# A change to a kernel

A Trainium2 kernel in raw Bass. Each change is traced through the code before it is run; then its result is given, and at the end why.

## The inputs

From the reference program:

~~~python
D_MODEL = 2048
BATCH = 1
SEQ = 512
DEPTH = 2
N_EVEN = (DEPTH + 1) // 2
N_ODD = DEPTH // 2
RWKV_WIDTH = D_MODEL // 2
RWKV_HEAD = 64
RWKV_HEADS = RWKV_WIDTH // RWKV_HEAD
RWKV_LORA = 64
S5_WIDTH = D_MODEL // 2
S5_GROUP = 16
S5_GROUPS = S5_WIDTH // S5_GROUP
S5_STATE = 64
A_IN = 4 * RWKV_WIDTH + 2 * RWKV_LORA
B_IN = 2 * S5_WIDTH
EVEN_IN = A_IN + B_IN
EVEN_MIX = RWKV_WIDTH + S5_WIDTH
MLA_HEADS = 16
QK_NOPE = 128
QK_ROPE = 64
V_HEAD = 128
Q_LORA = 512
KV_LORA = 512
MLA_WIDTH = MLA_HEADS * V_HEAD
ODD_IN = Q_LORA + KV_LORA + QK_ROPE + MLA_WIDTH
ROPE_BASE = 10000.0
Q_BLOCK = 128
NORM_EPS = 1e-6
LNX_EPS = 64e-5
kernel_name = 'hybrid_rwkv7_s5_mla_trunk'
~~~

The reference program's inputs, by name, type and shape:

~~~text
x: float32 [1, 512, 2048]
c: float32 [1, 2048]
positions: int32 [1, 512]
ev_ada_w: float32 [1, 2048, 6144]
ev_ada_b: float32 [1, 6144]
ev_norm_pre: float32 [1, 2048]
ev_norm_post: float32 [1, 2048]
ev_w_in: float32 [1, 2048, 6272]
ev_mu: float32 [1, 4224]
ev_w0: float32 [1, 1024]
ev_w2: float32 [1, 64, 1024]
ev_a0: float32 [1, 1024]
ev_a2: float32 [1, 64, 1024]
ev_k_k: float32 [1, 1024]
ev_k_a: float32 [1, 1024]
ev_r_k: float32 [1, 1024]
ev_lnx_g: float32 [1, 1024]
ev_lnx_b: float32 [1, 1024]
ev_lam_re: float32 [1, 64, 64]
ev_lam_im: float32 [1, 64, 64]
ev_log_dt: float32 [1, 64]
ev_b_re: float32 [1, 64, 64, 16]
ev_b_im: float32 [1, 64, 64, 16]
ev_c_re: float32 [1, 64, 16, 64]
ev_c_im: float32 [1, 64, 16, 64]
ev_d: float32 [1, 1024]
ev_glu_w: float32 [1, 1024, 1024]
ev_glu_b: float32 [1, 1024]
ev_w_out: float32 [1, 2048, 2048]
od_ada_w: float32 [1, 2048, 6144]
od_ada_b: float32 [1, 6144]
od_norm_pre: float32 [1, 2048]
od_norm_post: float32 [1, 2048]
od_w_in: float32 [1, 2048, 3136]
od_q_norm: float32 [1, 512]
od_w_q_up: float32 [1, 512, 3072]
od_kv_norm: float32 [1, 512]
od_w_kv_up: float32 [1, 512, 4096]
od_w_out: float32 [1, 2048, 2048]
~~~

## The kernel

This version passes the check below. Parts that the changes do not touch are left out, as marked.

~~~python
import concourse.bass as bass
from concourse import mybir
from contextlib import ExitStack
import numpy as np
F32 = mybir.dt.float32
F32R = mybir.dt.float32r
ALU = mybir.AluOpType
ACT = mybir.ActivationFunctionType
AX = mybir.AxisListType
P = 128
D = 2048
L = 512
# ... lines 13 to 16 left out
HN = 64
CH = 64
NC = L // CH
LEVELS = 6
DECAY = float(np.exp(-0.5))
# ... lines 22 to 44 left out
VECTORS = (("c", 16), ("mu", 33), ("pre0", 16), ("ab0", 32), ("w0", 8), ("a0", 8),
           ("kk", 8), ("ka", 8), ("rk", 8), ("lnxg", 8), ("lnxb", 8), ("glub", 8),
# ... lines 47 to 51 left out
class Chain:
    def __init__(self, eng, sem):
        self.eng, self.sem, self.base, self.n = eng, sem, 0, 0
# ... lines 55 to 61 left out
    def enter(self, i, per, first=0):
        self.saved, self.per = self.base + self.n, per
        self.base, self.n = i * per + (self.saved - first * per), 0
# ... lines 65 to 86 left out
def rwkv_jobs():
# ... lines 88 to 93 left out
    for u in range(2):
        jobs.add(("bonus", u), "dve")
        for x in "bk":
            for c in range(0, NC, 2):
                jobs.add(("pairs", x, u, c), "dve")
        for x in "bkv":
            for c in range(0, NC, 4):
                jobs.add(("turn", x, u, c), "act")
    for n in range(LEVELS):
        for u in range(2):
            for c in range(0, NC, 4):
                jobs.add(("at", n, u, c), "dve")
        for u in range(2 if n else 0):
            for c in range(0, NC, 4):
# ... lines 108 to 110 left out
    for c in range(NC):
# ... lines 112 to 122 left out
def s5_count(turn, key, among=tuple(S5_JOBS)):
# ... lines 124 to 156 left out
def trunk(nc, A, out):
    ctx = ExitStack()
    with ctx:
# ... lines 160 to 163 left out
        def sb(name, shape, dt=F32):
            size = 4
            for n in shape[1:]:
                size *= n
            here = top[0]
            top[0] += (size + 31) // 32 * 32
            assert top[0] <= start + slab_bytes, (name, top[0] - start - slab_bytes)
            return nc.alloc_sbuf_tensor_at(name, shape, dt, offset=here)
        def sem(name):
            return ctx.enter_context(nc.semaphore(name))
# ... lines 174 to 199 left out
        res = [sb(f"res{s}", [P, 2, L]) for s in range(2)]
        ures = [sb(f"ures{s}", [P, TT, 256]) for s in range(2)]
        assert top[0] <= top1
        keep2 = keep + (D + L) * 4
        top[0] = top1
        post_b = sb("post_b", [P, D])
        acc = sb("acc", [P, 3, D])
        here = top[0]
        ztmp = sb("ztmp", [P, 2, L])
        top[0] = here
        diag1 = acc[:, 2, 0:TT * P].rearrange("p (t q) -> p t q", t=TT)
        ada2 = [sb(f"ada2_{s}", [P, D]) for s in range(2)]
        here = top[0]
        ada1 = [sb(f"ada1_{s}", [P, D]) for s in range(A_SLOTS)]
        top[0] = here
        zh = sb("zh", [P, KT, L], F32R)
        zl = sb("zl", [P, KT, L], F32R)
        top[0] = keep2
        blk1 = sb("blk1", [P, P])
        starts = sb("starts", [P, L])
        tri = sb("tri", [P, 3 * CH])
        corner = sb("corner", [P, LEVELS + 1, P])
        two = lambda name, shape: [sb(f"{name}{u}", shape) for u in range(2)]
        rkv = two("rkv", [P, 3, L])
        lora = two("lora", [P, 2, P])
        rwkv_gate = top[0]
        sg = two("sg", [P, L])
        rate = two("rate", [P, L])
        cum = two("cum", [P, L])
        grow = two("grow", [P, NC, CH + 1])
        bonus = two("bonus", [P, L])
        ra = two("ra", [P, NC, 3 * CH])
        wu = two("wu", [P, 2, P])
        state = two("state", [P, 2, P])
        b_t, k_t, v_t = two("b_t", [P, NC, P]), two("k_t", [P, NC, P]), two("v_t", [P, NC, P])
        here = top[0]
        shrink = two("shrink", [P, L])
        kn, sq, root = two("kn", [P, L]), two("sq", [P, L]), two("root", [P, L])
        kp, bv = two("kp", [P, L]), two("bv", [P, L])
        top[0] = here
        rb, rk = two("rb", [P, NC, 3 * CH]), two("rk_", [P, NC, 3 * CH])
        b_d, k_d, v_d = two("b_d", [P, NC, P]), two("k_d", [P, NC, P]), two("v_d", [P, NC, P])
        inv, at_inv, inv_t = b_d, k_d, v_d
        rj = rwkv_jobs()
        y_t = [k_t[u][:, 0:4, :].rearrange("p c s -> p (c s)") for u in range(2)]
        top[0] = keep2
        top[0] = keep2 + P * 4
        swap = sb("swap", [P, P])
        sign = sb("sign", [P, 2])
        expo = sb("expo", [P, NP])
        count = sb("count", [P, C8])
        lam = sb("lam", [P, 3, G])
        assert top[0] <= keep2 + (P + L) * 4
        top[0] = keep2 + (P + L) * 4
        bc = sb("bc", [P, 4, G, GP])
        top[0] += rwkv_gate - top[0] - 2 * P * 2 * 4
        d_row = sb("d_row", [GP, G, GP])
        zst = sb("zst", [P, GB, C8])
        assert top[0] == rwkv_gate + 2 * L * 4
        e1 = [sb(f"e1_{n}", [P, G]) for n in range(12)]
        pw_re, pw_im, pt1, pt2 = (sb(n, [P, NP, G]) for n in ("pw_re", "pw_im", "pt1", "pt2"))
        turn8, mag8 = sb("turn8", [P, G]), sb("mag8", [P, G])
        bb = [sb(f"bb{n}", [P, GB, GP]) for n in range(2)]
        t5f = sb("t5f", [P, GB, GP])
        turn5 = sb("turn5", [P, GB, C8])
        turn5_tmp = sb("turn5_tmp", [P, GB, C8])
        wvt = sb("wvt", [P, GB, T8, GP])
        wvt2 = sb("wvt2", [P, GB, T8 + 1, GP])
        ucm = sb("ucm", [C8, T8, P])
        ugm = sb("ugm", [C8, GB, P])
        cosc, sinc, decay8, uc = (two(n, [P, GB, C8]) for n in ("cosc", "sinc", "decay8", "uc"))
        wc = two("wc", [P, GB, (T8 + 1) * GP])
        wv, w3 = two("wv", [P, GB, P]), two("w3", [P, GB, P])
        kpad = [sb(f"kpad{n}", [GP, GB, 2 * P]) for n in range(2)]
        t5a, t5b = sb("t5a", [P, GB, C8]), sb("t5b", [P, GB, C8])
        vin, xst = sb("vin", [P, GB, C8]), sb("xst", [P, GB, C8])
        ycm = sb("ycm", [C8, T8, P])
# ... lines 277 to 302 left out
        qn, qp, key9 = ([sb(f"{n}{a}", [P, L]) for a in range(2)] for n in ("qn", "qp", "key"))
        v9 = sb("v9", [P, TT, 2 * P])
        assert top[0] <= keep + 80 * 1024
        top[0] = keep + 144 * 1024
        pt9 = [sb(f"pt9{n}", [P, L]) for n in range(2)]
        neg_tri = sb("neg_tri", [P, P])
        stat = sum_parts
        aj = attention_jobs()
        mix_tiles = y6[:, :, :].rearrange("p a (b t) -> p (a b) t", t=L)
        ps = [ctx.enter_context(nc.psum_tensor(f"ps{i}", [P, 512], F32)) for i in range(8)]
        def col(name, i, n=1):
            o = COLS[name][0]
            return cols[:, o + i:o + i + n]
        def rcol(name, i, j=0, step=1, rows=slice(0, P)):
            o, n = COLS[name]
            return cols[rows, o:o + n // step * step].rearrange("p (a b) -> p a b", b=step)[:, i, j:j + 1]
        raw_full = [sem(f"raw_full{s}") for s in range(2)]
        hi_ready, lo_ready, piece_used = sem("hi_ready"), sem("lo_ready"), sem("piece_used")
        phase_over = sem("phase_over")
        dve_chain, act_chain = sem("dve_chain"), sem("act_chain")
        cols_in, ident_in, x_in, gb_in, gp1_in = (sem(n) for n in (
            "cols_in", "ident_in", "x_in", "gb_in", "gp1_in"))
        consts_set, csilu_set = sem("consts_set"), sem("csilu_set")
        ada1_full = [sem(f"ada1_full{s}") for s in range(A_SLOTS)]
        ada2_full = [sem(f"ada2_full{s}") for s in range(2)]
        ada1_used, ada2_used = sem("ada1_used"), sem("ada2_used")
        acc_ready, mod_sums, mod_ready = sem("acc_ready"), sem("mod_sums"), sem("mod_ready")
        x_normed, x_turned, z_scaled = sem("x_normed"), sem("x_turned"), sem("z_scaled")
        z_ready, root_done = sem("z_ready"), sem("root_done")
        proj_out = sem("proj_out")
        mixed = sem("mixed")
        res_stored = [sem(f"res_stored{s}") for s in range(2)]
        u_stored = [sem(f"u_stored{s}") for s in range(2)]
# ... lines 336 to 342 stand in the diff
            "norm_root", "bonus_ready", "bonus_in", "operands", "v_blocks", "state_zero"))
        y_out, y_centred, y_squared = sem("y_out"), sem("y_centred"), sem("y_squared")
        y_ready, y_copied, y_normed, y_summed = (sem(n) for n in (
            "y_ready", "y_copied", "y_normed", "y_summed"))
        mix_stored = sem("mix_stored")
        s5_in, d_in, ucm_in, kpad_ready, u_grouped, zeros_set = (sem(n) for n in (
            "s5_in", "d_in", "ucm_in", "kpad_ready", "u_grouped", "zeros_set"))
        s_job, s_act = sem("s_job"), sem("s_act")
        s5_angle, s5_sine, s5_mag = sem("s5_angle"), sem("s5_sine"), sem("s5_mag")
        w_ready, x_ready, w3_in = sem("w_ready"), sem("x_ready"), [sem(f"w3_in{n}") for n in range(2)]
        gy_stored = sem("gy_stored")
        gy_in, sgt_in = ([sem(f"{n}{s}") for s in range(2)] for n in ("gy_in", "sgt_in"))
        gy_split, glu_out, glu_mixed = sem("gy_split"), sem("glu_out"), sem("glu_mixed")
        mix_in, mix_split, out_read, h_in, out_scaled, squares_summed = (sem(n) for n in (
            "mix_in", "mix_split", "out_read", "h_in", "out_scaled", "squares_summed"))
        h_ready, h_stored = sem("h_ready"), sem("h_stored")
        rope_in, angle, rope_sine = sem("rope_in"), sem("angle"), sem("rope_sine")
        in1_read, key_rotated, key_folded = (sem(n) for n in (
            "in1_read", "key_rotated", "key_folded"))
        c_squared, c_summed, c_root, c_hi, c_split = (sem(n) for n in (
            "c_squared", "c_summed", "c_root", "c_hi", "c_split"))
        a_job, a_act, a_dve = sem("a_job"), sem("a_act"), sem("a_dve")
        max_ready, probs_ready, o_ready, o_read = (sem(n) for n in (
            "max_ready", "probs_ready", "o_ready", "o_read"))
        block = ctx.enter_context(nc.Block())
        def load_piece(sp, k, n):
            s = n % 2
            if isinstance(k, int) and k == 0 and n < 2:
                pass
            else:
                sp.wait_ge(hi_ready, k * 2 + (n - 1))
                sp.wait_ge(lo_ready, k * 2 + (n - 1))
            sp.dma_start(raw[s][:, :], A["ws"][k + n // 2, s]).then_inc(raw_full[s], 16)
# ... lines 376 to 401 left out
        def _(sp):
# ... lines 403 to 415 left out
            sp.dma_start(gp[0][:, :], A["rows"][0].partition_broadcast(P)).then_inc(gb_in, 16)
            sp.dma_start(post_b[:, :], A["rows"][1].partition_broadcast(P)).then_inc(gb_in, 16)
            load_piece(sp, 0, 2)
            sp.wait_ge(phase_over, 3)
            sp.dma_start(gp[1][:, :], A["rows"][2].partition_broadcast(P)).then_inc(gp1_in, 16)
# ... lines 421 to 435 left out
            sp.dma_start(post_b[:, :], A["rows"][3].partition_broadcast(P)).then_inc(gb_in, 16)
# ... lines 437 to 443 left out
            def load_pair(k, u):
                sp.dma_start(rkv[u][:, :, :], of_pair[k, u, :, 0:3]).then_inc(pair_in[u], 16)
# ... lines 446 to 499 left out
            for h in range(2):
                half = slice(h * FT // 2, (h + 1) * FT // 2)
# ... lines 502 to 524 left out
                load_piece(sp, k, P_OUT0 + 3)
            store_h(h1_d, 0)
            sp.wait_ge(phase_over, 3 * 5)
            sp.dma_start(pos[:, :], A["pos"].partition_broadcast(P)).then_inc(rope_in, 16)
            sp.dma_start(rope_c[:, :], A["rope_c"]).then_inc(rope_in, 16)
            sp.dma_start(fold[:, :], A["fold"]).then_inc(rope_in, 16)
            sp.dma_start(neg_tri[:, :], A["neg_tri"]).then_inc(rope_in, 16)
            load_piece(sp, 0, P_IN1 + 2)
            with sp.Fori(0, 12) as k:
                load_piece(sp, k, P_IN1 + 3)
                load_piece(sp, k, P_IN1 + 4)
            with sp.Fori(0, 8) as k:
                load_piece(sp, k, P_UP + 2)
                load_piece(sp, k, P_UP + 3)
            for first, end in ((0, 2), (2, 7)):
                with sp.Fori(first, end) as k:
                    load_piece(sp, k, P_OUT1 + 2)
                    load_piece(sp, k, P_OUT1 + 3)
                if first == 0:
                    sp.wait_ge(mix_split, 2 * KT)
                    sp.dma_start(x6[:, :, :], h1_d.rearrange("(a p) d -> p a d", p=P)).then_inc(h_in, 16)
            store_h(out[0], 1)
            sp.wait_ge(h_stored, 32 * TT)
        @block.gpsimd
        def _(pool):
            pool.memset(ones[:, :], 1.0).then_inc(consts_set, 1)
            with pool.Fori(0, P_GLU // 2) as k:
                split_lo(pool, k, 0)
                split_lo(pool, k, 1)
            split_lo(pool, P_GLU // 2, 0)
            pool.wait_ge(phase_over, 6)
            for b in (v_d, b_d, k_d):
                for u in range(2):
                    pool.memset(b[u][:, :, :], 0.0).then_inc(blocks_zero, 1)
# ... lines 559 to 564 stand in the diff
                    pool.wait_ge(y_summed, k * 2 + (u + 1))
                    pool.wait_ge(sg_in[u], k * 16 + 16)
                    pool.tensor_tensor(sg[u][:, :], y_t[u], sg[u][:, :], ALU.mult).then_inc(y_ready, 1)
            pool.wait_ge(phase_over, 3 * 3)
            for zeros in (kpad[0][:, :, :], kpad[1][:, :, :], xst[:, :, 0:1]):
                pool.memset(zeros, 0.0).then_inc(zeros_set, 1)
            split_lo(pool, P_GLU // 2, 1)
            with pool.Fori(P_GLU // 2 + 1, N_PIECES // 2) as k:
                split_lo(pool, k, 0)
                split_lo(pool, k, 1)
        @block.scalar
        def _(act):
            ch = Chain(act, act_chain)
            act.wait_ge(cols_in, 16)
            act.activation(csilu[:, :], col("c", 0, 16), ACT.Silu).then_inc(csilu_set, 1)
            def norm_stage(layer, xt, ztmp, squares):
                if layer == 0:
                    act.wait_ge(x_in, 16)
                for t in range(TT):
                    if layer == 1:
                        act.wait_ge(h_ready, t + 1)
                    ch(act.activation(squares[t], xt[:, t, :], ACT.Square, accum_out=small[:, t:t + 1]))
                ch.wait()
                act.activation(small[:, 4:8], small[:, 0:4], ACT.Sqrt, bias=EPS,
                               scale=1.0 / D).then_inc(root_done, 1)
                if layer == 0:
                    split_hi(act, 0, 0)
                act.wait_ge(mod_ready, 3 * layer + 1)
                for k in range(KT):
                    act.wait_ge(x_turned, KT * layer + k + 1)
                    if k >= 2:
                        act.wait_ge(z_ready, KT * layer + k - 1)
                    act.activation(ztmp[:, k % 2, :], ps[2 + k % 2][:, :], ACT.Identity,
                                   bias=modc[layer][:, k:k + 1],
                                   scale=modc[layer][:, 16 + k:17 + k]).then_inc(z_scaled, 1)
# ... lines 600 to 622 left out
            with act.Fori(0, 6) as k:
                ch.enter(k, 2)
# ... lines 625 to 628 left out
            with act.Fori(6, 8) as k:
                ch.enter(k, 4, 6)
# ... lines 631 to 649 left out
            for k in range(8, 10):
                for u in range(2):
                    u_group(k, u, k == 8)
            for k in range(10, 12):
                for u in range(2):
                    if k * 4 + 2 * u + 4 < P_GLU:
                        split_hi(act, k * 2, 2 * u + 3)
                        split_hi(act, k * 2, 2 * u + 4)
                    act.wait_ge(piece_used, k * 4 + (2 * u + 3))
                    act.wait_ge(res_stored[u], 16 * (k - 2))
                    ch(act.activation(res[u][:, 0, :], ps[2 * u][:, :], ACT.Silu))
                    act.activation(res[u][:, 1, :], ps[2 * u + 1][:, :], ACT.Silu).then_inc(proj_out, 1)
                    ch.wait()
                    act.wait_ge(proj_out, k * 2 + (u + 3))
                    act.dma_start(sgate_d[(k - 10) * 2 + u].rearrange("j p t -> p j t"),
                                  res[u][:, :, :]).then_inc(res_stored[u], 16)
            over(act, 2)
            act.wait_ge(blocks_zero, 6)
            act.sem_inc(r_act, 1)
            with act.Fori(0, FT // 2) as k:
                ch.enter(k, 2)
                def job(key):
                    act.wait_ge(r_job, k * len(rj.jobs) + rj.number(key))
                    return ps[rj.bank(key)]
                for u in range(2):
                    act.wait_ge(pair_in[u], k * 32 + 32)
                    act.activation(sq[u][:, :], rkv[u][:, 1, :], ACT.Square,
                                   scale=rcol("kk", k, u, 2)).then_inc(key_squared, 1)
                for u in range(2):
                    b = job(("decay", u))
                    act.activation(cum[u][:, :], b[:, :], ACT.Sigmoid,
                                   bias=rcol("w0", k, u, 2)).then_inc(r_act, 1)
                    b = job(("rate", u))
# ... lines 683 to 702 stand in the diff
                        for c in range(0, NC, 4):
                            b = job(("turn", x, u, c))
                            act.activation(to[u][:, c:c + 4, :].rearrange("p c s -> p (c s)"),
                                           b[:, :], ACT.Copy).then_inc(r_act, 1)
                for u in range(2):
                    act.wait_ge(r_dve, k * rj.total("dve") + (1 + rj.copies(("bonus", u))))
                    act.activation(bonus[u][:, :], bonus[u][:, :], ACT.Identity,
                                   bias=rcol("lnxb", k, u, 2)).then_inc(bonus_ready, 1)
                for c in range(NC):
                    for n, x in enumerate("wu"):
                        for u in range(2):
                            b = job((x, c, u))
                            act.activation(wu[u][:, n, :], b[:, 0:P], ACT.Copy).then_inc(r_act, 1)
                for u in range(2):
                    act.wait_ge(y_centred, k * 2 + (u + 1))
                    act.activation(sq[u][:, :], y_t[u], ACT.Square).then_inc(y_squared, 1)
                for u in range(2):
                    b = job(("var", u))
                    act.activation(root[u][:, :], b[:, :], ACT.Sqrt, bias=LNX_EPS,
                                   scale=1.0 / HN).then_inc(r_act, 1)
                ch.leave(FT // 2)
            over(act, 3)
            act.wait_ge(y_ready, FT + 2)
            act.wait_ge(s5_in, 16 * 6)
            act.activation(e1[0][:, :], lam[:, 2, :], ACT.Exp).then_inc(s5_mag, 1)
            act.wait_ge(s5_angle, 1)
            act.activation(e1[3][:, :], e1[1][:, :], ACT.Exp).then_inc(s5_mag, 1)
            act.activation(pt1[:, :, :], pw_re[:, :, :], ACT.Exp).then_inc(s5_mag, 1)
            act.activation(mag8[:, :], mag8[:, :], ACT.Exp).then_inc(s5_mag, 1)
            act.activation(e1[4][:, :], e1[2][:, :], ACT.Sin, scale=SAFE_TURN).then_inc(s5_sine, 1)
            act.activation(e1[5][:, :], e1[2][:, :], ACT.Sin, scale=SAFE_TURN / 2).then_inc(s5_sine, 1)
            act.activation(pt2[:, :, :], pw_im[:, :, :], ACT.Sin, scale=SAFE_TURN / 2).then_inc(s5_sine, 1)
            act.wait_ge(s5_sine, 3)
            act.activation(pw_im[:, :, :], pw_im[:, :, :], ACT.Sin, scale=SAFE_TURN).then_inc(s5_sine, 1)
# ... lines 737 to 744 left out
            def sines(k, n):
                act.wait_ge(s5_angle, k * 2 + (n + 2))
                ch(act.activation(cosc[n][:, :, :], turn5[:, :, :], ACT.Sin, scale=SAFE_TURN / 2))
                act.activation(sinc[n][:, :, :], turn5[:, :, :], ACT.Sin, scale=SAFE_TURN)\
# ... lines 749 to 785 left out
            def act_turn(turn, b, f, g):
                if not isinstance(turn, int) and turn[1] == 0:
                    ch.enter(turn[0], 2, 1)
# ... lines 789 to 817 left out
            def out_stage(layer):
# ... lines 819 to 823 left out
                with act.Fori(0, turns) as k:
                    ch.enter(k, 6)
# ... lines 826 to 832 left out
                act.activation(small[:, 4:8], small[:, 0:4], ACT.Sqrt, bias=EPS,
                               scale=1.0 / D).then_inc(root_done, 1)
# ... lines 835 to 841 left out
            act.activation(r2[:, :], r1[:, :], ACT.Sin, scale=SAFE_TURN / 2).then_inc(rope_sine, 1)
            act.wait_ge(rope_sine, 1)
            act.activation(r1[:, :], r1[:, :], ACT.Sin, scale=SAFE_TURN).then_inc(rope_sine, 1)
# ... lines 845 to 850 left out
            with act.Fori(0, 2) as k:
                ch.enter(k, 2)
# ... lines 853 to 856 left out
            for first, end in ((0, 2), (2, 4)):
                with act.Fori(first, end) as k:
                    ch.enter(k, 2, first)
# ... lines 860 to 863 left out
                if first == 0:
                    act.wait_ge(c_summed, 1)
                    for n, to in enumerate((ktmp, rms_kv)):
                        act.activation(to[:, :], ps[4 + n][:, :], ACT.Sqrt, bias=EPS,
                                       scale=1.0 / 512).then_inc(c_root, 1)
# ... lines 869 to 873 left out
            with act.Fori(0, H // 2) as k:
# ... lines 875 to 881 left out
                for a in range(2):
                    for b in range(TT):
# ... lines 884 to 886 left out
                        act.activation(probs[a][:, b, 0:w], p[:, 0:w], ACT.Exp, scale=SCALE,
# ... lines 888 to 899 left out
        def _(pe):
# ... lines 901 to 987 left out
                if k == 10:
                    pe.wait_ge(mod_ready, 3)
                    column_sums(ps[4]).then_inc(mod_sums, 1)
            pe.wait_ge(proj_out, 2 + 24)
            over(pe, 2)
            with pe.Fori(0, FT // 2) as k:
                def has_read(*keys):
                    for who, count in (("dve", r_dve), ("act", r_act)):
                        counts = [1 + rj.copies(x) for x in keys if rj.engine(x) == who]
                        if counts:
                            pe.wait_ge(count, k * rj.total(who) + max(counts))
                def bank(key, *needs):
                    old = rj.before(key)
                    has_read(*needs, *([] if old is None else [old]))
                    return ps[rj.bank(key)]
                def mm(out_ap, a, b, start, stop):
                    return pe.matmul(out_ap, a, b, start=start, stop=stop)
                pe.wait_ge(r_act, k * rj.total("act") + 1)
                pe.wait_ge(r_dve, k * rj.total("dve") + 1)
                for u in range(2):
                    pe.wait_ge(pair_in[u], k * 32 + 32)
                    for n, x in enumerate(("decay", "rate")):
                        b = bank((x, u))
                        mm(b[:, :], lora[u][:, n, :], lo_in[:, :], True, True).then_inc(r_job, 1)
                for u in range(2):
                    b = bank(("norm", u))
                    pe.wait_ge(mask_in, 64)
                    pe.wait_ge(key_squared, k * 2 + (u + 1))
                    mm(b[:, :], blk1[:, :], sq[u][:, :], True, True).then_inc(r_job, 1)
                for u in range(2):
                    b = bank(("bonus", u))
                    pe.wait_ge(bonus_in, k * 2 + (u + 1))
                    mm(b[:, :], blk1[:, :], bonus[u][:, :], True, True).then_inc(r_job, 1)
# ... lines 1021 to 1027 stand in the diff
                            last.then_inc(r_job, 1)
                    for x, src in (("b", b_d), ("k", k_d), ("v", v_d)):
                        for c in range(0, NC, 4):
                            b = bank(("turn", x, u, c))
                            if x == "v":
                                pe.wait_ge(v_blocks, k * 4 + (2 * u + 2))
                            for i in range(4):
                                last = pe.transpose(b[:, i * P:(i + 1) * P],
                                                    src[u][:, c + i, :], ident[:, :])
                            last.then_inc(r_job, 1)
                for n in range(LEVELS):
                    for u in range(2):
                        for c in range(0, NC, 4):
                            b = bank(("at", n, u, c), ("pairs", "b", u, c + 2) if n == 0 else
                                     ("at", 0, u, c) if n == 1 else ("inv", n - 1, u, c))
                            for i in range(4):
                                if n == 0:
                                    last = pe.transpose(b[:, i * P:(i + 1) * P],
                                                        rb[u][:, c + i, CH:], ident[:, :])
                                else:
                                    last = mm(b[:, i * P:(i + 1) * P], rb[u][:, c + i, CH:],
                                              inv[u][:, c + i, :], True, True)
                            last.then_inc(r_job, 1)
                    for u in range(2 if n else 0):
                        for c in range(0, NC, 4):
                            for x in ("inv", "invT") if n < LEVELS - 1 else ("invT",):
                                b = bank((x, n, u, c), ("at", n, u, c),
                                         *([("invT", n - 1, u, c)] if n > 1 else []))
                                for i in range(4):
                                    t = inv_t[u][:, c + i, :]
                                    y = at_inv[u][:, c + i, :]
                                    last = mm(b[:, i * P:(i + 1) * P], *((t, y) if x == "inv" else (y, t)),
                                              True, True)
                                last.then_inc(r_job, 1)
                for c in range(NC):
                    old, new = c % 2, (c + 1) % 2
                    for u in range(2):
                        b = bank(("w", c, u), *([] if c else [("turn", "v", u, 4),
                                                              ("pairs", "k", u, 6)]))
                        mm(b[:, 0:P], rk[u][:, c, CH:], v_t[u][:, c, :], True, False)
# ... lines 1068 to 1071 left out
                        mm(b[:, 0:P], ra[u][:, c, CH:], state[u][:, old, :], False, True)\
# ... lines 1073 to 1084 left out
                    for u in range(2):
                        y = ps[6 + u][:, c * CH:(c + 1) * CH]
                        mm(y, state[u][:, old, :], ra[u][:, c, 0:CH], True, False)
                        mm(y, wu[u][:, 1, :], rb[u][:, c, 0:CH], False, False)
                        last = mm(y, v_t[u][:, c, :], rk[u][:, c, 0:CH], False, True)
                        if c == NC - 1:
# ... lines 1091 to 1095 left out
                for u in range(2):
                    b = bank(("var", u))
                    pe.wait_ge(y_squared, k * 2 + (u + 1))
                    mm(b[:, :], blk1[:, :], sq[u][:, :], True, True).then_inc(r_job, 1)
# ... lines 1100 to 1217 left out
            with pe.Fori(0, H // 2) as k:
                def read9(*keys):
                    for who, count in (("dve", a_dve), ("act", a_act)):
                        turn = aj.total(who)
                        counts = [turn + aj.copies(x) for x in keys if aj.engine(x) == who]
# ... lines 1223 to 1257 left out
                for a in range(2):
                    for b in range(TT):
                        w, q = (b + 1) * P, slice(b * P, (b + 1) * P)
# ... lines 1261 to 1309 left out
        def _(dve):
# ... lines 1311 to 1413 left out
            with dve.Fori(2, 8) as k:
                ch.enter(k, 6, 2)
# ... lines 1416 to 1419 left out
            with dve.Fori(8, 10) as k:
                for u in range(2):
                    add_ada2(k, u, 3)
            dve.wait_ge(ada2_used, 4 * KT)
            dve.sem_inc(acc_ready, 1)
            dve.wait_ge(mod_sums, 3)
            finish_gate(1)
            dve.sem_inc(mod_ready, 1)
            dve.wait_ge(mod_sums, 4)
            finish_columns(1, ps[4])
            dve.sem_inc(mod_ready, 1)
            over(dve, 2)
            for u in range(2):
                ch(dve.memset(ra[u][:, :, :], 0.0))
                ch(dve.memset(grow[u][:, :, 0:1], 1.0))
            ch.wait()
            dve.wait_ge(blocks_zero, 6)
            dve.wait_ge(mask_in, 64)
            def rwkv_turn(k):
                def read(key):
                    dve.wait_ge(r_job, k * len(rj.jobs) + rj.number(key))
                    return ps[rj.bank(key)]
                chunks = lambda ap: ap.rearrange("p (c t) -> p c t", c=NC)
                for u in range(2):
                    dve.memset(state[u][:, 0, :], 0.0).then_inc(state_zero, 1)
                dve.wait_ge(y_normed, k * 2 + 2)
                for u in range(2):
                    b = read(("norm", u))
                    ch(dve.tensor_scalar(root[u][:, :], b[:, :], 1e-24, None, ALU.max))
                    ch.wait()
                    dve.sem_inc(norm_max, 1)
                    dve.sem_inc(r_dve, 1)
                for u in range(2):
# ... lines 1453 to 1460 stand in the diff
                    ch(dve.reciprocal(root[u][:, :], root[u][:, :]))
                    ch(dve.tensor_scalar(bv[u][:, :], rate[u][:, :], -1.0, rcol("ka", k, u, 2),
                                         ALU.add, ALU.mult))
                    ch.wait()
                    ch(dve.scalar_tensor_tensor(kn[u][:, :], key, rcol("kk", k, u, 2),
                                                root[u][:, :], ALU.mult, ALU.mult))
                    ch(dve.scalar_tensor_tensor(kp[u][:, :], bv[u][:, :], 1.0, key,
                                                ALU.add, ALU.mult))
                    ch.wait()
                    ch(dve.scalar_tensor_tensor(bonus[u][:, :], r, rcol("rk", k, u, 2),
                                                kp[u][:, :], ALU.mult, ALU.mult))
# ... lines 1472 to 1477 stand in the diff
                    for h in range(2):
                        rows, blk = slice(64 * h, 64 * h + 64), slice(64 * h, 64 * h + 64)
                        ch(dve.scalar_tensor_tensor(
                            ra[u][rows, :, CH + 64 * h:CH + 64 * h + 64], chunks(kn[u][rows, :]),
# ... lines 1482 to 1492 stand in the diff
                    for x, to in (("b", rb), ("k", rk)):
                        for c in range(0, NC, 2):
                            b = read(("pairs", x, u, c))
                            dve.tensor_tensor(
# ... lines 1497 to 1502 stand in the diff
                    for c in range(0, NC, 4):
                        b = read(("at", 0, u, c))
                        over_4 = lambda m: m.unsqueeze(1).broadcast_to((P, 4, P))
                        t, t_t = inv[u][:, c:c + 4, :], inv_t[u][:, c:c + 4, :]
                        ch(dve.tensor_tensor(t, quad(b), over_4(corner[:, 0, :]), ALU.mult))
                        ch(dve.tensor_tensor(t_t, rb[u][:, c:c + 4, CH:], over_4(corner[:, LEVELS, :]),
                                             ALU.mult))
                        ch.wait()
                        ch(dve.tensor_tensor(t, t, eye, ALU.add))
                        ch(dve.tensor_tensor(t_t, t_t, eye, ALU.add))
                        ch.wait()
                        dve.sem_inc(r_dve, 1)
                for n in range(1, LEVELS):
                    for u in range(2):
                        for c in range(0, NC, 4):
                            b = read(("at", n, u, c))
                            dve.tensor_tensor(
                                at_inv[u][:, c:c + 4, :], quad(b),
                                corner[:, n, :].unsqueeze(1).broadcast_to((P, 4, P)), ALU.mult)\
                               .then_inc(r_dve, 1)
                    for u in range(2):
                        for c in range(0, NC, 4):
                            for x, to in (("inv", inv), ("invT", inv_t)) if n < LEVELS - 1 else \
                                    (("invT", inv_t),):
                                b = read((x, n, u, c))
                                t = to[u][:, c:c + 4, :]
                                dve.tensor_tensor(t, quad(b), t, ALU.add).then_inc(r_dve, 1)
                for c in range(NC):
                    for u in range(2):
                        b = read(("s", c, u))
                        dve.tensor_scalar(state[u][:, (c + 1) % 2, :], b[:, 0:P],
                                          grow[u][:, c, CH:], None, ALU.mult).then_inc(r_dve, 1)
                for u in range(2):
                    dve.wait_ge(y_out, k * 2 + (u + 1))
                    dve.tensor_copy(y_t[u], ps[6 + u][:, :]).then_inc(y_copied, 1)
                for u in range(2):
                    b = read(("mean", u))
                    ch(dve.scalar_tensor_tensor(y_t[u], b[:, :], -1.0 / HN, y_t[u],
                                                ALU.mult, ALU.add))
                    ch.wait()
                    dve.sem_inc(r_dve, 1)
                    dve.sem_inc(y_centred, 1)
                for u in range(2):
                    y = y_t[u]
                    dve.wait_ge(r_act, k * rj.total("act") + 1 + rj.copies(("var", u)))
                    ch(dve.reciprocal(root[u][:, :], root[u][:, :]))
                    ch.wait()
                    dve.scalar_tensor_tensor(y, y, rcol("lnxg", k, u, 2), root[u][:, :],
                                             ALU.mult, ALU.mult).then_inc(y_normed, 1)
# ... lines 1552 to 1558 stand in the diff
            def do(ins):
                ch(ins)
                ch.wait()
            def tt(o, a, b, op):
                do(dve.tensor_tensor(o, a, b, op))
            def ts(o, a, s1, op0, s2=None, op1=ALU.bypass):
                do(dve.tensor_scalar(o, a, s1, s2, op0, op1))
            def fraction(x, tmp):
                ts(tmp, x, MAGIC, ALU.add)
                ts(tmp, tmp, -MAGIC, ALU.add)
                tt(x, x, tmp, ALU.subtract)
            def to_turns(x, tmp):
                ts(tmp, x, 1.0 / TURN, ALU.mult, MAGIC, ALU.add)
                ts(tmp, tmp, -MAGIC, ALU.add)
                do(dve.scalar_tensor_tensor(x, tmp, -TURN_A, x, ALU.mult, ALU.add))
                do(dve.scalar_tensor_tensor(x, tmp, -TURN_B, x, ALU.mult, ALU.add))
                ts(x, x, 1.0 / TURN, ALU.mult, 0.5, ALU.min)
                ts(x, x, -0.5, ALU.max)
            e = [x[:, :] for x in e1]
            lam_re, lam_im = lam[:, 0, :], lam[:, 1, :]
            over_g = lambda ap: ap.unsqueeze(1).broadcast_to((P, NP, G))
            powers = expo[:, :].unsqueeze(2).broadcast_to((P, NP, G))
            dve.wait_ge(y_ready, FT + 2)
            dve.wait_ge(s5_in, 16 * 6)
            dve.wait_ge(s5_mag, 1)
            tt(e[1], lam_re, e[0], ALU.mult)
            tt(e[2], lam_im, e[0], ALU.mult)
            to_turns(e[2], e[6])
            tt(pw_re[:, :, :], over_g(e[1]), powers, ALU.mult)
            tt(pw_im[:, :, :], over_g(e[2]), powers, ALU.mult)
            fraction(pw_im[:, :, :], pt2[:, :, :])
            ts(mag8[:, :], e[1], float(T8), ALU.mult)
            ts(turn8[:, :], e[2], float(T8), ALU.mult)
            fraction(turn8[:, :], e[6])
# ... lines 1593 to 1627 left out
            def tables(turn, k, n):
# ... lines 1629 to 1639 left out
                def outer(o, first, powers_n, one, two):
# ... lines 1641 to 1645 left out
                    one, two = (ap.unsqueeze(2).broadcast_to(shape) for ap in (one, two))
                    ch(dve.tensor_tensor(o, pr, one, ALU.mult))
                    ch(dve.tensor_tensor(wvt2[:, :, 0:m, :], pi, two, ALU.mult))
# ... lines 1649 to 1693 left out
            def dve_turn(turn, b, f, g):
                if not isinstance(turn, int) and turn[1] == 0:
                    ch.enter(turn[0], 2 * 30, 1)
# ... lines 1697 to 1740 left out
            def finish_layer(layer):
                dve.wait_ge(mix_split, KT * (layer + 1))
                with dve.Fori(0, 4) as k:
                    ch.enter(k, 8)
# ... lines 1745 to 1839 left out
            with dve.Fori(0, FT // 2) as k:
                ch.enter(k, 26)
                attention_turn(k, True)
                ch.leave(FT // 2)
            with dve.Fori(FT // 2, H // 2) as k:
                ch.enter(k, 24, FT // 2)
# ... lines 1846 to 1852 left out
def arrange(i):
    f = lambda n: np.ascontiguousarray(i[n])
    def groups(w, rows, width):
        n = w.shape[1] // width
        w = w.reshape(rows // P, P, n, width).transpose(2, 1, 0, 3)
        return w.reshape(-1, P, rows // P * width)
# ... lines 1859 to 1884 left out
    vec = {"c": f("c")[0], "mu": f("ev_mu")[0], "pre0": f("ev_norm_pre")[0],
           "ab0": f("ev_ada_b")[0, :2 * D], "w0": f("ev_w0")[0], "a0": f("ev_a0")[0],
           "kk": f("ev_k_k")[0], "ka": f("ev_k_a")[0], "rk": f("ev_r_k")[0],
# ... lines 1888 to 1891 left out
    return {
# ... lines 1893 to 1895 left out
        "rows": np.stack([f("ev_ada_b")[0, 2 * D:], f("ev_norm_post")[0],
# ... lines 1897 to 1906 left out
def lora_and_masks(f):
# ... lines 1908 to 1911 left out
    head, t = i // CH, i % CH
    tri = np.concatenate([t[:, None] <= np.arange(CH)[None],
# ... lines 1914 to 1917 left out
    return {"lora": lora, "tri": tri.astype(np.float32), "corner": corner.astype(np.float32),
            "blk1": (head[:, None] == head[None]).astype(np.float32),
            "starts": np.tile((np.arange(L) % CH != 0).astype(np.float32), (P, 1))}
# ... lines 1921 to 1947 left out
~~~

## The check

Each version is built for the chip and then run in the instruction-level simulator with its race detector on. The run must end, and the outputs must be finite and agree with the reference within bounds. A version can fail by a data race, a semaphore race, a deadlock, NaN or inf, wrong values, a read of memory that it has not written, or a refusal by the build. The simulator fills memory that was never written with NaN and refuses most reads of bytes that still belong to an earlier tile.

## Change 1, to the kernel above

~~~diff
--- before.py
+++ after.py
@@ -336,7 +336,7 @@
         mask_in = sem("mask_in")
         pair_in, sg_in = ([sem(f"{n}{u}") for u in range(2)] for n in ("pair_in", "sg_in"))
         r_job, r_dve, r_act = sem("r_job"), sem("r_dve"), sem("r_act")
-        blocks_zero = sem("blocks_zero")
+        blocks_zero, keys_decayed = sem("blocks_zero"), sem("keys_decayed")
         key_squared, cum_done, exp_done, norm_max = (sem(n) for n in (
             "key_squared", "cum_done", "exp_done", "norm_max"))
         norm_root, bonus_ready, bonus_in, operands, v_blocks, state_zero = (sem(n) for n in (
@@ -559,6 +559,15 @@
             pool.sem_inc(y_ready, 2)
             with pool.Fori(0, FT // 2) as k:
                 for u in range(2):
+                    pool.wait_ge(exp_done, k * 2 + (u + 1))
+                    pool.wait_ge(bonus_in, k * 2 + (u + 1))
+                    for h in range(2):
+                        rows, blk = slice(64 * h, 64 * h + 64), slice(64 * h, 64 * h + 64)
+                        pool.tensor_tensor(
+                            k_d[u][rows, :, blk], kp[u][rows, :].rearrange("p (c t) -> p c t", c=NC),
+                            shrink[u][rows, :].rearrange("p (c t) -> p c t", c=NC), ALU.mult)\
+                            .then_inc(keys_decayed, 1)
+                for u in range(2):
                     pool.wait_ge(bonus_ready, k * 2 + (u + 1))
                     pool.wait_ge(y_normed, k * 2 + (u + 3))
                     pool.tensor_tensor(y_t[u], y_t[u], bonus[u][:, :], ALU.add).then_inc(y_summed, 1)
@@ -683,20 +692,20 @@
                     act.activation(rate[u][:, :], b[:, :], ACT.Sigmoid,
                                    bias=rcol("a0", k, u, 2)).then_inc(r_act, 1)
                 for u in range(2):
+                    act.wait_ge(norm_max, k * 2 + (u + 1))
+                    act.activation(root[u][:, :], root[u][:, :], ACT.Sqrt).then_inc(norm_root, 1)
+                for u in range(2):
+                    act.wait_ge(cum_done, k * 2 + (u + 1))
+                    ch(act.activation(grow[u][:, :, 1:], cum[u][:, :].rearrange(
+                        "p (c t) -> p c t", c=NC), ACT.Exp, scale=-DECAY))
+                    act.activation(shrink[u][:, :], cum[u][:, :], ACT.Exp, scale=DECAY)\
+                       .then_inc(exp_done, 1)
+                for u in range(2):
                     for h in range(2):
                         act.activation(
                             v_d[u][64 * h:64 * h + 64, :, 64 * h:64 * h + 64],
                             rkv[u][64 * h:64 * h + 64, 2, :].rearrange("p (c t) -> p c t", c=NC),
                             ACT.Copy).then_inc(v_blocks, 1)
-                for u in range(2):
-                    act.wait_ge(norm_max, k * 2 + (u + 1))
-                    act.activation(root[u][:, :], root[u][:, :], ACT.Sqrt).then_inc(norm_root, 1)
-                for u in range(2):
-                    act.wait_ge(cum_done, k * 2 + (u + 1))
-                    ch(act.activation(grow[u][:, :, 1:], cum[u][:, :].rearrange(
-                        "p (c t) -> p c t", c=NC), ACT.Exp, scale=-DECAY))
-                    act.activation(shrink[u][:, :], cum[u][:, :], ACT.Exp, scale=DECAY)\
-                       .then_inc(exp_done, 1)
                 act.wait_ge(y_ready, k * 2 + 2)
                 for u in range(2):
                     for x, to in (("b", b_t), ("k", k_t), ("v", v_t)):
@@ -1021,7 +1030,10 @@
                     for x, src in (("b", b_d), ("k", k_d)):
                         for c in range(0, NC, 2):
                             b = bank(("pairs", x, u, c))
-                            pe.wait_ge(operands, k * 2 + (u + 1))
+                            if x == "b":
+                                pe.wait_ge(operands, k * 2 + (u + 1))
+                            else:
+                                pe.wait_ge(keys_decayed, k * 4 + (2 * u + 2))
                             for i in range(2):
                                 last = mm(b[:, i * 192:i * 192 + 192], src[u][:, c + i, :],
                                           ra[u][:, c + i, :], True, True)
@@ -1453,8 +1465,8 @@
                     dve.wait_ge(r_act, k * rj.total("act") + 1 + rj.copies(("decay", u)))
                     dve.tensor_tensor_scan(cum[u][:, :], starts[:, :], cum[u][:, :], 0.0,
                                            ALU.mult, ALU.add).then_inc(cum_done, 1)
-                for u in range(2):
-                    r, key, v = (rkv[u][:, n, :] for n in range(3))
+                def keys(u):
+                    r, key = (rkv[u][:, n, :] for n in range(2))
                     dve.wait_ge(y_ready, k * 2 + 2)
                     dve.wait_ge(norm_root, k * 2 + (u + 1))
                     dve.wait_ge(r_act, k * rj.total("act") + 1 + rj.copies(("rate", u)))
@@ -1472,6 +1484,7 @@
                     ch(dve.tensor_tensor(bv[u][:, :], kn[u][:, :], rate[u][:, :], ALU.mult))
                     ch.wait()
                     dve.sem_inc(bonus_in, 1)
+                def decayed(u):
                     dve.wait_ge(exp_done, k * 2 + (u + 1))
                     ch(dve.tensor_tensor(ra[u][:, :, 0:CH], chunks(rkv[u][:, 0, :]),
                                          grow[u][:, :, 1:], ALU.mult))
@@ -1482,11 +1495,9 @@
                             -1.0, grow[u][rows, :, 0:CH], ALU.mult, ALU.mult))
                         ch(dve.tensor_tensor(b_d[u][rows, :, blk], chunks(bv[u][rows, :]),
                                              chunks(shrink[u][rows, :]), ALU.mult))
-                        ch(dve.tensor_tensor(k_d[u][rows, :, blk], chunks(kp[u][rows, :]),
-                                             chunks(shrink[u][rows, :]), ALU.mult))
                     ch.wait()
                     dve.sem_inc(operands, 1)
-                for u in range(2):
+                def take_pairs(u):
                     b = read(("bonus", u))
                     dve.tensor_tensor(bonus[u][:, :], b[:, :], rkv[u][:, 2, :], ALU.mult)\
                        .then_inc(r_dve, 1)
@@ -1497,6 +1508,12 @@
                                 to[u][:, c:c + 2, :], b[:, 0:384].rearrange("p (c s) -> p c s", c=2),
                                 tri[:, :].unsqueeze(1).broadcast_to((P, 2, 3 * CH)), ALU.mult)\
                                .then_inc(r_dve, 1)
+                keys(0)
+                decayed(0)
+                keys(1)
+                decayed(1)
+                take_pairs(0)
+                take_pairs(1)
                 quad = lambda b: b[:, :].rearrange("p (c s) -> p c s", c=4)
                 eye = ident[:, :].unsqueeze(1).broadcast_to((P, 4, P))
                 for u in range(2):
@@ -1552,7 +1569,7 @@
             dve.sem_inc(r_dve, 1)
             dve.sem_inc(y_normed, 2)
             with dve.Fori(0, FT // 2) as k:
-                ch.enter(k, 48)
+                ch.enter(k, 44)
                 rwkv_turn(k)
                 ch.leave(FT // 2)
             over(dve, 3)
~~~

### Trace

1. The diff, in order.
 - New semaphore `keys_decayed`.
 - Pool turn head: two half-partition `tensor_tensor` per u, reading `kp[u]` and `shrink[u]`, writing `k_d[u]` diagonal blocks, each adding 1 to `keys_decayed`.
 - ACT: the `v_d` copies move behind `norm_root` and the `grow`/`shrink` exponentials.
 - PE: pairs "b" wait `operands`; pairs "k" wait `keys_decayed`.
 - DVE: loops become `keys`, `decayed`, `take_pairs`, called 0, 0, 1, 1, 0, 1; the `k_d` products go; `v` is dropped.
 - `ch.enter(k, 48)` becomes 44.

2. Chain count. The removed `ch(dve.tensor_tensor(k_d...` ran for h in 0,1 and u in 0,1, which is 4 links. 48 - 4 = 44, and no other `ch` call is added or lost. The constant agrees.

3. Semaphore values. Pool adds 2 per u, so 4 per turn. PE waits `k * 4 + (2 * u + 2)`: at k=0 that is 2 and 4; at k=2, 10 and 12; at k=3, 14 and 16. Only Pool increments, in u order with the same instruction kind, and each wait equals the full count through that u. A wait for 2 is met by the two u=0 products or by later ones only if a core finished those first; Pool instructions complete on all eight cores, and each core takes them in order. The counts match.

4. Deadlock? Pool at turn k waits `exp_done` and `bonus_in` for u=0. `exp_done` needs `cum_done` from DVE; `bonus_in` comes from `keys(0)`, which waits `norm_root` from ACT and `y_ready` k*2+2. At k=0 the initial `pool.sem_inc(y_ready, 2)` supplies 2; at k=1 the value 4 comes from Pool's own previous tail. `keys(1)` waits only on ACT, PE and the previous turn too. `decayed(0)` waits `exp_done`, which ACT gives before `v_d` now. No wait leads back to a later Pool step.

5. Operand legality. Pool touches `kp`, `shrink`, `k_d`, all SBUF; each operand starts at partition 0 or 64. The shapes are [64, 8, 64] on each side: `kp` 512 columns split by NC=8, `k_d` 8 chunks by 64. The engine is allowed to do this, and PSUM is not touched.

6. Who writes the new inputs? `shrink[u]` comes from ACT with `.then_inc(exp_done, 1)`, and Pool waits that. `kp[u]` comes from DVE before a `ch.wait()`, and `dve.sem_inc(bonus_in, 1)` follows it after another. Pool's waits cover both reads. The off-diagonal zeros of `k_d` come from Pool's memset at k=0, ahead of `blocks_zero`, which DVE waited before its loop.

7. Does Pool at turn 1 overwrite `k_d` while the old turn uses it? `inv, at_inv, inv_t = b_d, k_d, v_d`, so `k_d` is `at_inv`. DVE read the level jobs through `read((x, n, u, c))` in turn 0, hence PE had finished with `at_inv`, and `bonus_in` of turn 1 comes later on DVE. The wait closes this.

8. ACT reorder. `v_d` moves later than before, so the previous turn's `inv_t` readers are further behind. Its reader, the "turn v" transposes, waits `v_blocks` k*4+(2u+2), still incremented the same number of times. `grow` and `shrink` keep their `cum_done` wait. This closes.

9. Overlays of the buffers Pool now reads. The code sets `here = top[0]`, allocates `shrink`, `kn, sq, root`, `kp, bv`, then resets `top[0] = here` and allocates `rb, rk`. In bytes per partition from `here`: shrink0 0–2048, shrink1 2048–4096, kn0 4096–6144, kn1 to 8192, sq0 and sq1 to 12288, root0 and root1 to 16384, kp0 16384–18432, kp1 to 20480, bv0 and bv1 to 24576. An `rb` is 8 × 192 × 4 = 6144, so rb0 is 0–6144, rb1 6144–12288, rk0 12288–18432, rk1 18432–24576. Thus rb0 is laid over shrink0, shrink1 and kn0; rk0 over root and kp0; rk1 over kp1 and bv.

10. Does something hold DVE's write of rk back until Pool has read kp? `take_pairs(0)` for "k" uses `read(("pairs", "k", 0, c))`. PE issues that job after `keys_decayed` reaches 2, so Pool's u=0 products are complete and kp0 is free. For rk1, `keys_decayed` 4 protects kp1. These close.

11. Does something hold DVE's write of rb0 back until Pool has read shrink0 and shrink1? In `take_pairs(0)` the first write is `to[u][:, c:c + 2, :]` with `to` = rb, u=0, c=0: bytes 0–1536, inside shrink0. Its only wait is `read(("pairs", "b", 0, 0))`. PE's path to that job is `bank(...)`, which waits only `r_dve` and `r_act`, then `operands` k*2+1. The `keys_decayed` wait stands in the `else` branch, used only by "k". The preceding bonus jobs wait `bonus_in`, which Pool does not signal. DVE itself has no `keys_decayed` wait, and ACT's earlier steps have none either.

12. By hand at k=0: DVE signals `bonus_in` 1, runs `decayed(0)` (`operands` 1), `keys(1)` (`bonus_in` 2), then `decayed(1)`. Pool starts the u=1 products only after `bonus_in` 2. DVE then does five products in `decayed(1)`, the bonus product, and rb0 at c=0, 2, 4, 6. c=2 writes 1536–3072 and c=4 writes 3072–4608, both in shrink1. Pool's reads of `shrink[1][rows, :]` are ordered only before `keys_decayed` 3 and 4, which nobody has waited for yet: PE reaches the wait for 4 in the u=1 pairs "k", after all u=0 pairs. PE's wait for 2 before pairs "k" of u=0 also comes after the pairs "b" whose results DVE writes over shrink0. The same missing edge exists at k=2 and k=3.

13. Was this safe before? DVE itself read `shrink[u]` in both trips and closed with `ch.wait()` before any pair was taken. Removing those products to Pool removed that order. The skill page on the architecture says engines are independent and synchronize only through semaphores, so DVE's later position proves nothing about Pool.

14. Weighing. Counts, deadlock, operands, `kp` and `k_d` hold. The Pool reads of `shrink[0]` and `shrink[1]` against DVE's rb0 writes over the same bytes have no edge on any schedule, from the first turn. Values may even come out right if Pool finishes early, so the race report should come first.

Verdict before the run: it fails with a data race (chance of passing: 5 in 100).

### Result

The version failed with a data race.

~~~text
RaceCondition: Single-core race (core 0)
WRITE(rb0_129) without proper synchronization with prior op READ(shrink0_117) which is Pool instruction #85, but this WRITE is only synchronized with Pool instructions through #84.
Prior Instruction I-922 :  PL TensorTensor wait:S[bonus_in]>=R[Pool_tmp_918] out=[dt.float32@k_d0_135_set:[[1024, 64], [128, 8], [1, 64]]] in=[dt.float32@kp0_125_set:[[512, 64], [1, 512]], dt.float32@shrink0_117_set:[[512, 64], [1, 512]]] op=AluOpType.mult  update:S[keys_decayed]++1
Current Instruction I-8121 : DVE TensorTensor wait:S[r_job]>=R[DVE_tmp_8118] out=[dt.float32@rb0_129_set:[[1536, 128], [1, 384]]] in=[dt.float32@ps1_set:[[512, 128], [1, 384]], dt.float32@tri_89_set:[[192, 128], [0, 2], [1, 192]]] op=AluOpType.mult  update:S[r_dve]++1
~~~

## Trying a fix

Steps 11 and 12 found it: Pool #85 (I-922) reads `shrink0_117`, and DVE I-8121, writing `rb0_129`, is synchronized only through #84. DVE must wait for all four products before `take_pairs(0)`, since rb0 covers both shrink tiles; one wait also guards the next turn's `shrink` and `kp`.

~~~diff
--- before.py
+++ after.py
@@ -1513,4 +1513,5 @@
                 keys(1)
                 decayed(1)
+                dve.wait_ge(keys_decayed, k * 4 + 4)
                 take_pairs(0)
                 take_pairs(1)
~~~

Pool adds four per turn, so `k * 4 + 4` covers every read of `shrink` and `kp` before any rb or rk write. Pool's two conditions for u=1 are met by `keys(1)` and by ACT, both before this wait, so no cycle arises, and the 44 chain links stay. The remaining risk is the later `v_d` copies: a reload of `rkv` on a left-out line may likely have leaned on their old place. A pass is favoured. Chance of passing: 82 in 100.

The patched version passed the check.

The pass confirms that a DVE wait for all four Pool products closes the reported race and that the count and the order of waits hold in the check; the patched version was not run on a chip. The patch cures the fault and keeps the products on Pool. It orders somewhat more than the bytes require: the bonus product and rb0 at c=0 now also wait for the u=1 products, though the former needs neither wait and the latter only u=0. The forecast's worry about `rkv` was a guess at left-out lines, and no failure bore it out.

## Why change 1 failed

Overlaid SBUF bytes need an edge from the last reader to the next writer. The overlay comes from `top[0] = here`, which gives the bytes of `shrink` to `rb`; in change 1 no wait puts Pool's reads of `shrink` before DVE's writes of `rb0`.

In the first kernel DVE made all four `k_d` products of a turn itself and closed them with `ch.wait()` before either set of pairs.

A chip is exposed too: the Trainium skill's architecture page says engines synchronize only through semaphores and that unsynced access to the same memory is a real hazard. Whether DVE actually overtakes Pool there is not run.

The trace in hindsight. Step 11 decided it, with step 9's byte map: the [1, 384] output in the message fits the 1536 bytes of two chunks.

Step 12 is false in "both in shrink1". With `shrink1` at 2048–4096, c=2 (1536–3072) also covers the last 512 bytes of `shrink0`, and c=4 (3072–4608) runs 512 bytes into `kn0`. Step 11 is loose in "the first write": `take_pairs(0)` first writes `bonus[u]`, and the write to `rb` comes next; the missing edge is the same.

The message shows the race over `shrink0`. The `shrink1` overlap named in step 12 is not in the message but follows from the code. The patched version keeps that layout, so its wait before `take_pairs(0)` has to count the u=1 products as well: a wait for `k * 4 + 2` there would leave `shrink1` open.

To carry over. When a read moves to another engine, look up which later writes land on the bytes it reads, in the same tile or in one overlaid on it, and require each of them to be ordered after the read's completion, by a wait on its own engine or through other engines.
